# A change to a kernel

A Trainium2 kernel in raw Bass. Each change is traced through the code before it is run; then its result is given, and at the end why.

## The inputs

From the reference program:

~~~python
D_MODEL = 1024
BATCH = 1
SEQ = 1024
DEPTH = 1
CHUNK = 64
POOL_WIDTH = D_MODEL // 2
POOL_WINDOWS = (2, 4, 8, 16)
N_POOL_GROUPS = len(POOL_WINDOWS)
POOL_GROUP = POOL_WIDTH // N_POOL_GROUPS
ATTN_WIDTH = D_MODEL - POOL_WIDTH
HEAD_DIM = 64
N_HEADS = ATTN_WIDTH // HEAD_DIM
Q_BLOCK = 128
IN_WIDTH = POOL_WIDTH + 3 * ATTN_WIDTH + N_HEADS
N_EXPERTS = 32
TOP_K = 4
D_EXPERT = D_MODEL
SWIGLU_LIMIT = 7.0
SWIGLU_ALPHA = 1.702
EXPERT_BLOCK = 128
RMS_EPS = 1e-5
kernel_name = 'hybrid_pool_fox_moe_block'
_drawn_inputs = setup_inputs
def setup_inputs(seed: int = 0) -> dict:
    key = jax.random.key(seed)
    ks = jax.random.split(key, 16)
    f32 = jnp.float32
    L = DEPTH
    def nrm(k, shape, scale):
        return jax.random.normal(k, shape, f32) * scale
    return {
        'x': nrm(ks[0], (BATCH, SEQ, D_MODEL), 1.0),
        'g_mix': 1.0 + nrm(ks[1], (L, D_MODEL), 0.05),
        'w_in': nrm(ks[2], (L, D_MODEL, IN_WIDTH), D_MODEL ** -0.5),
        'b_forget': 2.0 + nrm(ks[3], (L, N_HEADS), 0.5),
        'w_pool': nrm(ks[4], (L, N_POOL_GROUPS, POOL_GROUP, POOL_GROUP), POOL_GROUP ** -0.5),
        'pool_scale': 1.0 + nrm(ks[5], (L, POOL_WIDTH), 0.1),
        'w_out': nrm(ks[6], (L, D_MODEL, D_MODEL), D_MODEL ** -0.5),
        'g_ffn': 1.0 + nrm(ks[7], (L, D_MODEL), 0.05),
        'w_router': nrm(ks[8], (L, D_MODEL, N_EXPERTS), D_MODEL ** -0.5),
        'b_router': nrm(ks[9], (L, N_EXPERTS), 0.01),
        'w_up': nrm(ks[10], (L, N_EXPERTS, D_MODEL, 2 * D_EXPERT), D_MODEL ** -0.5),
        'b_up': nrm(ks[11], (L, N_EXPERTS, 2 * D_EXPERT), 0.01),
        'w_down': nrm(ks[12], (L, N_EXPERTS, D_EXPERT, D_MODEL), D_EXPERT ** -0.5),
        'b_down': nrm(ks[13], (L, N_EXPERTS, D_MODEL), 0.01),
        'g_final': 1.0 + nrm(ks[14], (D_MODEL,), 0.05),
    }
def setup_inputs(seed=0):
    import zlib
    import numpy as np
    out = dict(_drawn_inputs(seed))
    spreads = {}
    factors = {'b_up': 8.0, 'b_down': 8.0}
    for name, (base, spread) in spreads.items():
        noise = np.random.default_rng([zlib.crc32(name.encode()), seed]).standard_normal(out[name].shape)
        drawn = base * np.exp(spread * noise) if base else spread * noise
        out[name] = __import__('jax').numpy.asarray(drawn.astype(out[name].dtype))
    for name, factor in factors.items():
        out[name] = (out[name] * factor).astype(out[name].dtype)
    return out
~~~

## The kernel

This version passes the check below. Parts that the changes do not touch are left out, as marked.

~~~python
from contextlib import ExitStack, nullcontext
import numpy as np
import concourse.bass as bass
from concourse import mybir
F32 = mybir.dt.float32
F32R = mybir.dt.float32r
BF16 = mybir.dt.bfloat16
I32 = mybir.dt.int32
U32 = mybir.dt.uint32
ALU = mybir.AluOpType
ACT = mybir.ActivationFunctionType
AX = mybir.AxisListType
P = 128
D = 1024
S = 1024
KT = D // P
# ... lines 17 to 29 left out
CW = 512
NCH = 6
SLOTS = 160
MAX_ITEMS = 57 + 4
ITEMS = 64
WIDTHS = (128, 136, 152, SLOTS)
NCLS = len(WIDTHS)
# ... lines 37 to 42 stand in the diff
    def take(self, name, shape, dt, at=None):
        size = 1
        for n in shape[1:]:
            size *= n
        size *= 2 if dt == BF16 else 4
        off = self.at if at is None else at
        if at is None:
            self.at += (size + 31) // 32 * 32
            assert self.at <= self.end, (name, self.at, self.end)
        return self.nc.alloc_sbuf_tensor_at(name, shape, dt, offset=off)
def build(nc, x, g_mix, w_in, b_forget, w_pool, pool_scale, w_out, g_ffn, w_router, b_router,
          w_up, b_up, w_down, b_down, g_final, ident_in, out):
    ctx = ExitStack()
    with ctx:
        def sem(name):
            return ctx.enter_context(nc.semaphore(name))
# ... lines 59 to 68 left out
        raw = [keep.take(f"weights{i}", [P, KT, CW], F32) for i in range(NCH)]
        raw_r = [keep.take(f"weights{i}_r", [P, KT, CW], F32R, at=raw_at + 4 * KT * CW * i) for i in range(NCH)]
# ... lines 71 to 82 left out
        psum = [ps[:, i * 512:(i + 1) * 512] for i in range(8)]
        psum2 = [ps[:, i * 1024:(i + 1) * 1024] for i in range(4)]
        s_raw = [sem(f"chunk_landed{i}") for i in range(NCH)]
        s_pd = sem("item_chunk_used")
# ... lines 87 to 90 left out
            return w[0, bass.ds(e, 1), :, c0:c0 + CW].rearrange("e (k p) n -> p (e k) n", p=P)
        def narrow_chunk(e, c):
# ... lines 93 to 98 stand in the diff
        w_out0 = w_out[0]
        pro_chunks = [cols(w_in0, PW + 2 * AW), cols(w_in0, 0), cols(w_in0, PW), cols(w_in0, PW + AW),
# ... lines 101 to 161 left out
        W_SLOT, HI_SLOT = (0, 2, 0, 2), (1, 3, 1, 3)
# ... lines 163 to 202 left out
        with nc.Block() as block:
            def w_round(act, c, q):
# ... lines 205 to 208 left out
                act.activation(quarter(raw_r[HI_SLOT[c]], q), quarter(raw[W_SLOT[c]], q), ACT.Copy).then_inc(s_va, 1)
            def w_rest(dve, c, q):
                dve.wait_ge(s_va, 4 * c + q + 1)
                dve.tensor_tensor(quarter(raw_r[W_SLOT[c]], q), quarter(raw[W_SLOT[c]], q),
                                  quarter(raw_r[HI_SLOT[c]], q).bitcast(F32), ALU.subtract).then_inc(s_vb, 1)
            def h_round(act, i):
                for b in range(2):
                    act.wait_ge(s_tr, 2 * i + b + 1)
                    act.activation(hT_r[:, 4 * b:4 * b + 4, i * P:(i + 1) * P],
                                   psum[4 + b][:].rearrange("p (k t) -> p k t", k=4), ACT.Copy).then_inc(s_hh, 1)
            def h_take_rest(dve, i):
                for b in range(2):
                    dve.wait_ge(s_hh, 2 * i + b + 1)
                    k, tok = slice(4 * b, 4 * b + 4), slice(i * P, (i + 1) * P)
                    dve.tensor_tensor(h_rest[:, k, tok], psum[4 + b][:].rearrange("p (k t) -> p k t", k=4),
                                      hT_r[:, k, tok].bitcast(F32), ALU.subtract).then_inc(s_hl, 1)
# ... lines 225 to 239 left out
            def _(sp):
# ... lines 241 to 244 left out
                for i in range(2, NT):
# ... lines 246 to 249 left out
                    if i == 3:
                        sp.dma_start(raw[W_SLOT[1]][:], pro_chunks[1]).then_inc(s_wi[1], 16)
# ... lines 252 to 259 left out
                sp.dma_start(raw[W_SLOT[2]][:], pro_chunks[2]).then_inc(s_wi[2], 16)
                sp.wait_ge(s_g, N_Q)
                sp.dma_start(raw[W_SLOT[3]][:], pro_chunks[3]).then_inc(s_wi[3], 16)
                for n in range(N_Q, GRP):
                    store(sp, n)
                    if n == N_Q + 12:
                        for slot in range(2):
                            sp.wait_ge(s_st[slot], stored_before(N_Q + slot + 4))
# ... lines 268 to 273 left out
            def _(pool):
# ... lines 275 to 293 left out
                for slot in range(4):
                    pool.wait_ge(s_st[slot], stored_before(8))
                for head in range(2):
                    load_v(pool, head, head)
            def evac(eng, n):
# ... lines 299 to 308 left out
                if n % 2 == 0:
                    eng.activation(dst, psum[n % 4][:], ACT.Copy).then_inc(s_ge[0], 1)
# ... lines 311 to 391 left out
            def _(dve):
# ... lines 393 to 440 left out
                for g in range(NG):
# ... lines 442 to 447 left out
                    src, w = u, 1
                    for lev in range(g + 1):
# ... lines 450 to 457 left out
                        src, w = dst, 2 * w
# ... lines 459 to 485 left out
            def _(pe):
# ... lines 487 to 513 left out
                def v_group(i):
# ... lines 515 to 517 left out
                    w, rest = raw_r[HI_SLOT[0]], raw_r[W_SLOT[0]]
# ... lines 519 to 565 left out
                for n in range(N_U, GRP):
# ... lines 567 to 570 left out
                    w, rest, f = raw_r[HI_SLOT[c]], raw_r[W_SLOT[c]], slice(t * P, (t + 1) * P)
# ... lines 572 to 627 left out
        def banks(n):
# ... lines 629 to 641 left out
        with nc.Block() as block:
# ... lines 643 to 660 left out
            def evac_pt(eng, j, n, parity):
                for tb, k0, blocks in banks(n):
# ... lines 663 to 667 left out
                    src = psum[5 + parity][:, 0:blocks * P].rearrange("p (k t) -> p k t", t=P)
# ... lines 669 to 673 left out
            def _(act):
# ... lines 675 to 689 left out
                with act.Fori(0, NH // 2) as j:
                    for n in range(QT):
# ... lines 692 to 701 left out
                        if n in (9, 13):
# ... lines 703 to 705 left out
                            act.activation(raw_r[half][:, q, :], raw[4 + half][:, q, :], ACT.Copy).then_inc(s_oh, 1)
                round_y(NH // 2 - 1, INNER)
            @block.vector
            def _(dve):
                dve.sem_inc(s_E[1], 1)
                dve.sem_inc(s_yl[OUTER], 1)
                dve.sem_inc(s_yl[INNER], 1)
                dve.sem_inc(s_Oy, 1)
# ... lines 714 to 727 left out
                def rest_y(j, part):
                    dve.wait_ge(s_yh[part], j + 1)
                    dve.tensor_tensor(four_tiles(ya_lo, j, part), psum[5 + part][:].rearrange("p (a b t) -> p a b t", a=2, b=2),
                                      four_tiles(ya_hi, j, part).bitcast(F32), ALU.subtract).then_inc(s_yl[part], 1)
                for n in (0, 1, 2):
                    neg_max(0, n)
                with dve.Fori(0, NH // 2) as j:
                    for n in range(QT):
# ... lines 736 to 749 left out
                        if n == 7:
                            dve.wait_ge(s_oh, 3 * j + 1)
                            dve.tensor_tensor(yp_lo[:, bass.ds(j, 1), :], ypool[:, bass.ds(j, 1), :],
                                              yp_hi[:, bass.ds(j, 1), :].bitcast(F32), ALU.subtract).then_inc(s_ol, 1)
                        if n in (11, 15):
# ... lines 755 to 757 left out
                            dve.tensor_tensor(raw_r[4 + half][:, q, :], raw[4 + half][:, q, :],
                                              raw_r[half][:, q, :].bitcast(F32), ALU.subtract).then_inc(s_ol, 1)
# ... lines 760 to 763 left out
            def _(pe):
                pe.sem_inc(s_T, 6)
                pe.sem_inc(s_O, 4)
# ... lines 767 to 896 left out
        tb_r = m.take("bias_table", [P, 2 * D], F32R)
# ... lines 898 to 910 left out
        part = m.take("last_part", [NE, ITEMS], F32)
# ... lines 912 to 915 left out
        N_CLS, N_ROW = 6, 21
        m = phase()
# ... lines 918 to 926 stand in the diff
        sg_at = m.at
        sg = m.take("glu_sigmoid", [P, 4, SLOTS], F32)
# ... lines 929 to 932 left out
        sgr = m.take("sigmoid_rows", [P, 512], F32, at=sg_at)
# ... lines 934 to 939 left out
        wh = [m.take(f"w_rounded{i}", [P, 2 * D], F32R, at=whi_at + 8 * D * i if i < 4 else WH4_AT) for i in range(5)]
# ... lines 941 to 952 left out
        selu = m.take("expert_select_up", [P, P], F32R)
# ... lines 954 to 968 left out
        BLK = (P, SLOTS - P)
# ... lines 970 to 977 left out
        s_xe = [sem("xg_even_done"), sem("xg_odd_done")]
# ... lines 979 to 981 left out
        s_eva = sem("down_evacuated")
        s_sg = sem("sigmoid_done")
        s_tm = sem("glu_lin_done")
        s_hf = sem("hidden_done")
        s_ua = sem("w_up_rounded")
# ... lines 987 to 993 stand in the diff
        s_uh = sem("hidden_r_done")
        s_ul = sem("hidden_rest_done")
# ... lines 996 to 998 left out
        s_bs = sem("expert_selects_done")
# ... lines 1000 to 1009 left out
        with nc.Block() as block:
# ... lines 1011 to 1025 left out
            def x_evac(eng, i, parity, blocks=2):
                for r in range(parity, 4, 2):
                    eng.wait_ge(s_xt, 4 * i + r + 1)
                    for b in range(blocks):
                        dst = xg[:, 2 * r:2 * r + 2, b * P:b * P + BLK[b]]
                        src = psum[4 + r][:, 2 * b * P:2 * (b + 1) * P].rearrange("p (k t) -> p k t", k=2)[:, :, 0:BLK[b]]
                        if parity == 0:
                            last = eng.activation(dst, src, ACT.Copy)
                        else:
                            last = eng.tensor_copy(dst, src)
                    last.then_inc(s_xe[parity], 1)
            @block.sync
            def _(sp):
# ... lines 1039 to 1052 left out
                for c in range(NCH):
# ... lines 1054 to 1056 left out
                    sp.dma_start(rows_of(raw[c], 2 if c < 4 else 4), narrow_chunk(e0, c)).then_inc(s_raw[c], 16)
                def next_chunks(i, narrow):
                    e = sp.value_load(tab[0:1, bass.ds(i + 1, 1)], min_val=0, max_val=NE - 1)
                    for c in range(NCH):
                        sp.wait_ge(s_pd, i * NCH + (c + 1))
                        if narrow:
                            sp.dma_start(rows_of(raw[c], 2 if c < 4 else 4), narrow_chunk(e, c)).then_inc(s_raw[c], 16)
                        else:
                            sp.dma_start(raw[c][:], item_chunk(e, c)).then_inc(s_raw[c], 16)
# ... lines 1066 to 1071 left out
                for i in range(NT):
                    if i % 4 == 0:
                        sp.wait_ge(s_pd, last * NCH + (1 + i // 4))
                    sp.dma_start(ac[i][:], acc_d[i * P:(i + 1) * P, :]).then_inc(s_fl[i // 4], 16)
                sp.wait_ge(s_pd, last * NCH + 3)
# ... lines 1077 to 1081 left out
            def _(pool):
# ... lines 1083 to 1130 left out
                pool.sem_inc(s_sd, 1)
# ... lines 1132 to 1139 left out
                with pool.Fori(0, n_items - 1) as i:
                    gather(i + 1)
                    pool.wait_ge(s_ye, 4 * i + 5)
                    pool.wait_ge(s_eva, 2 * i + 4)
# ... lines 1144 to 1149 left out
                    pool.sem_inc(s_sd, 1)
                pool.wait_ge(s_cur, n_items + 1)
                pool.wait_ge(s_pd, last * NCH + 3)
# ... lines 1153 to 1165 left out
            def _(act):
                def root(i):
# ... lines 1168 to 1172 left out
                    act.activation(tiny[:, 4:5], tiny[:, 3:4], ACT.Sqrt, bias=epsb[:], scale=1.0 / D).then_inc(s_xs, 1)
                def h2_t(i, b):
# ... lines 1175 to 1177 left out
                    act.activation(h2t[i % 2][:, 4 * b:4 * b + 4, :], psum[4 + b][:].rearrange("p (k t) -> p k t", k=4),
                                   ACT.Copy).then_inc(s_te, 1)
                def h2_rows(i):
                    act.wait_ge(s_xi, i + 1)
                    act.activation(h2r[i % 4][:], h2r[i % 4][:], ACT.Copy, scale=rst2[:, i:i + 1]).then_inc(s_h2, 1)
# ... lines 1183 to 1205 left out
                act.activation(tb_r[:, 0:D], bst[:, 0:D], ACT.Copy).then_inc(s_bh, 1)
                act.activation(tb_r[0:2 * NE, D:], bst[0:2 * NE, D:], ACT.Identity, bias=one[0:2 * NE, :]).then_inc(s_bh, 1)
                act.activation(tb_r[2 * NE:, D:], bst[2 * NE:, D:], ACT.Copy).then_inc(s_bh, 1)
                act.sem_inc(s_eva, 2)
                act.sem_inc(s_ye, 1)
# ... lines 1211 to 1213 left out
                def round_weights(i, c):
                    act.wait_ge(s_raw[c], 16 * i + 16)
                    for q in range(4):
                        act.activation(quarter(whi[c - 4], q), quarter(raw[c], q), ACT.Copy).then_inc(s_wa, 1)
                def round_hidden(i, part):
                    act.wait_ge(s_hf, 2 * i + part + 2)
                    act.activation(uh[:, 4 * part:4 * part + 4, :], hid[:, 4 * part:4 * part + 4, 0:P], ACT.Copy).then_inc(s_uh, 1)
# ... lines 1221 to 1226 left out
                def y_rest(item):
                    act.wait_ge(s_rd, 2 * item + 2)
                    for j in range(4):
                        q = slice(32 * j, 32 * j + 32)
                        last = act.activation(yr[1][0:32, 256 * j:256 * j + 256], psum[1][q, 0:256], ACT.Copy, scale=gc[q, 1:2])
                    return last
                def y_evac(i, w):
# ... lines 1234 to 1236 left out
                    for c in (4, 5):
                        act.wait_ge(s_pd, i * NCH + (c + 1))
                        for q in range(2):
                            last = act.activation(yr[0][:, (c - 4) * 512 + q * 256:(c - 4) * 512 + q * 256 + 256],
                                                  psum[2 * (c % 2)][:, q * 256:q * 256 + 256], ACT.Copy, scale=gc[:, 0:1])
                            if q == 0:
# ... lines 1243 to 1264 stand in the diff
                def select_down(i):
                    e = act.value_load(tab[0:1, bass.ds(i, 1)], min_val=0, max_val=NE - 1)
                    act.activation(selx[:], pme[:, bass.ds(e, 1)].to_broadcast([P, P]), ACT.Copy).then_inc(s_bs, 1)
                def sigmoid_rows(i, part):
                    if part == 0:
                        act.wait_ge(s_up, 5 * i + 2)
                    else:
                        act.wait_ge(s_pd, i * NCH + 4)
                    act.wait_ge(s_hf, 2 * i + part + 1)
                    act.activation(sgr[:], psum[part][:], ACT.Sigmoid, scale=ALPHA).then_inc(s_sg, 1)
                def hidden_round(i, part):
                    act.wait_ge(s_up, 5 * i + part + 4)
                    act.activation(uh[:, 4 * part:4 * part + 4, :], psum[6 + part][:].rearrange("p (k t) -> p k t", k=4),
                                   ACT.Copy).then_inc(s_uh, 1)
                def y_narrow(i):
                    act.wait_ge(s_sd, i + 1)
                    act.wait_ge(s_cur, i + 2)
                    for half in range(2):
                        act.wait_ge(s_rd, 2 * i + half + 1)
                        for q in range(2):
                            last = act.activation(yr[0][:, half * 512 + q * 256:half * 512 + q * 256 + 256],
                                                  psum[2 * half][:, q * 256:q * 256 + 256], ACT.Copy, scale=gc[:, 0:1])
                            if q == 0:
# ... lines 1288 to 1310 stand in the diff
                def item(i, w, blocks):
                    sigmoids(i, w)
# ... lines 1313 to 1315 left out
                def row_scale(source, j):
# ... lines 1317 to 1321 left out
                    act.activation(fs[:, NT + 2 + j:NT + 3 + j], fs[:, j:j + 1], ACT.Sqrt, bias=epsb[:],
                                   scale=1.0 / D).then_inc(s_fa2, 1)
                x_narrow(0)
# ... lines 1325 to 1332 stand in the diff
                    act.wait_ge(s_fl[i // 4], 64)
                    row_scale(ac[i][:], i)
# ... lines 1335 to 1342 left out
            def _(dve):
                step = [0]
                def done(ins):
                    step[0] += 1
                    ins.then_inc(s_dv, 1)
# ... lines 1348 to 1400 left out
                dve.tensor_tensor(ex[:], lg[:], top8[:, :, 0:1].to_broadcast([P, NT, NE]), ALU.subtract).then_inc(s_gl, 1)
                items = ioi[0:NE, :]
                count, over, rest = sm[:, 0:1], sm[:, 1:2], sm[:, 2:3]
# ... lines 1404 to 1427 left out
                done(dve.tensor_tensor(ina[:], ina[:], inb[:], ALU.subtract))
# ... lines 1429 to 1431 left out
                dve.scalar_tensor_tensor(out=row2[:, 1, :], in0=items, scalar=st[:, NCLS - 1:NCLS], in1=ina[:, NCLS - 1, :],
                                         op0=ALU.subtract, op1=ALU.mult)
                dve.tensor_scalar(row2[:, 0, :], tsum[:], ecol[:], None, ALU.mult)
                done(dve.tensor_tensor(part[:], tsum[:], ina[:, NCLS - 1, :], ALU.subtract))
# ... lines 1436 to 1438 left out
                done(dve.scalar_tensor_tensor(out=row2[:, 1, :], in0=row2[:, 1, :], scalar=float(SLOTS), in1=tsum[:],
                                              op0=ALU.mult, op1=ALU.subtract))
# ... lines 1441 to 1453 left out
                dve.sem_inc(s_tb, 1)
                def bias_tables():
# ... lines 1456 to 1461 left out
                    for r in (1, 3):
                        rest = slice(r * NE, (r + 1) * NE)
                        dve.tensor_tensor(tb_r[rest, 0:D], bst[rest, 0:D], tb_r[rest, 0:D].bitcast(F32), ALU.subtract)
                    rest = slice(NE, 2 * NE)
# ... lines 1466 to 1471 stand in the diff
                def position_col(i, blocks, steps=2):
                    slots = P if blocks == 1 else SLOTS
                    e = dve.value_load(tab[0:1, bass.ds(i, 1)], min_val=0, max_val=NE - 1)
                    dve.wait_ge(s_ip, i + 1)
                    dve.tensor_scalar(pcol[:].unsqueeze(2), posm[:, :, bass.ds(e, 1)], tbf[:, bass.ds(i, 1)], None,
                                      ALU.subtract).then_inc(s_pc, steps)
# ... lines 1478 to 1497 left out
                def weight_rest(i, c, quarters):
                    for q in quarters:
                        dve.wait_ge(s_wa, 8 * i + 4 * (c - 4) + q + 1)
                        dve.tensor_tensor(quarter(raw_r[c], q), quarter(raw[c], q), quarter(whi[c - 4], q).bitcast(F32),
                                          ALU.subtract).then_inc(s_wb, 1)
                def hidden_rest(i, part):
                    dve.wait_ge(s_uh, 2 * i + part + 1)
                    h = slice(4 * part, 4 * part + 4)
                    dve.tensor_tensor(ul[:, h, :], hid[:, h, 0:P], uh[:, h, :].bitcast(F32), ALU.subtract).then_inc(s_ul, 1)
                def evac(i, w, c, e):
                    dve.wait_ge(s_pd, i * NCH + (c + 1))
# ... lines 1509 to 1527 left out
                def gate_in(i):
                    e = dve.value_load(tab[0:1, bass.ds(i, 1)], min_val=0, max_val=NE - 1)
                    for b in range(2):
                        dve.wait_ge(s_rw[b], 16 * i + 16)
# ... lines 1532 to 1552 stand in the diff
                def lin_rows(i, part):
                    dve.wait_ge(s_up, 5 * i + 1 + 2 * part)
                    dve.tensor_scalar(lnr[:], psum[2 + part][:], LIMIT + 1.0, 1.0 - LIMIT, ALU.min, ALU.max).then_inc(s_evd, 2)
# ... lines 1556 to 1563 left out
                def hidden_t_rest(i, part):
                    dve.wait_ge(s_uh, 2 * i + part + 1)
                    h = slice(4 * part, 4 * part + 4)
                    dve.tensor_tensor(ul[:, h, :], psum[6 + part][:].rearrange("p (k t) -> p k t", k=4),
                                      uh[:, h, :].bitcast(F32), ALU.subtract).then_inc(s_ul, 1)
                def narrow(i, blocks):
                    position_col(i + 1, blocks, 1)
                    dve.wait_ge(s_ix, i + 1)
                    dve.tensor_copy(ixm[:], ixn[:]).then_inc(s_pc, 1)
# ... lines 1573 to 1580 stand in the diff
                    dve.wait_ge(s_gn, 2 * i + 2)
# ... lines 1582 to 1597 stand in the diff
                        piece_rest(i + 1, 0)
                        piece_rest(i + 1, 1)
# ... lines 1600 to 1611 left out
                x_rest(0)
                dve.wait_ge(s_rw[1], 16)
                dve.wait_ge(s_zy, 2)
                dve.wait_ge(s_bs, 1)
                piece_rest(0, 0)
                piece_rest(0, 1)
                def item(i, w, blocks):
# ... lines 1619 to 1622 left out
                    dve.tensor_copy(selx[:], pme[:, bass.ds(e, 1)].to_broadcast([P, P])).then_inc(s_bs, 2)
                    dve.wait_ge(s_sd, i + 1)
                    dve.wait_ge(s_ye, 4 * i + 1)
                    dve.wait_ge(s_eva, 2 * i + 2)
# ... lines 1627 to 1659 left out
                for half in range(2):
                    dve.wait_ge(s_pd, last * NCH + (half + 5))
# ... lines 1662 to 1667 left out
            def _(pe):
# ... lines 1669 to 1760 left out
                def group(i, w, c):
                    if c == 0:
                        pe.wait_ge(s_eva, 2 * i + 1)
                        pe.wait_ge(s_xe[0], 2 * i + 2)
                        pe.wait_ge(s_xe[1], 2 * i + 2)
                    elif c == 1:
                        pe.wait_ge(s_eva, 2 * i + 2)
                    else:
                        pe.wait_ge(s_evd, 4 * i + c - 1)
                    pe.wait_ge(s_raw[c], 16 * i + 16)
                    for t in range(4):
                        o = psum[2 * (c % 2) + t // 2][:, (t % 2) * w:(t % 2 + 1) * w]
                        for k in range(KT):
                            last = pe.matmul(o, raw[c][:, k, t * P:(t + 1) * P], xg[:, k, 0:w],
                                             start=(k == 0), stop=(k == KT - 1))
                    last.then_inc(s_pd, 1)
                def rest_product(i, part):
                    pe.wait_ge(s_hf, 2 * i + part + 2)
                    for k in range(4 * part, 4 * part + 4):
                        for j in range(4):
                            c, n = 4 + j // 2, 256 * (j % 2)
                            last = pe.matmul(psum[1][32 * j:32 * j + 32, 0:256], hid[:, k, P:], raw[c][:, k, n:n + 256],
                                             start=(k == 0), stop=False)
                    if part == 1:
                        for j in range(4):
                            last = pe.matmul(psum[1][32 * j:32 * j + 32, 0:256], selx[:, 0:32].bitcast(F32),
                                             tb_r[:, 256 * j:256 * j + 256].bitcast(F32), start=False, stop=True)
                    last.then_inc(s_rd, 1)
                def split_down(i, w, blocks, x_next):
                    for c in (4, 5):
                        pe.wait_ge(s_raw[c], 16 * i + 16)
                    pe.wait_ge(s_bs, 2 * i + 2)
                    for part in range(2):
# ... lines 1794 to 1797 left out
                        for c in (4, 5):
                            if part == 0:
                                pe.wait_ge(s_evd, 4 * i + c - 1)
                            for k in range(4 * part, 4 * part + 4):
                                if k % 2 == 0:
                                    pe.wait_ge(s_wa, 8 * i + 4 * (c - 4) + k // 2 + 1)
                                if part == 0 and x_next:
                                    x_transpose(k + 4 * (c - 4), blocks)
                                pe.matmul(psum[2 * (c % 2)][:], uh[:, k, :], whi[c - 4][:, k, :], start=(k == 0), stop=False)
# ... lines 1807 to 1813 stand in the diff
                            pe.matmul(o, selx[:], tb_r[:, (c - 4) * CW:(c - 3) * CW], start=False, stop=True).then_inc(s_pd, 1)
                def x_narrow(i):
                    for k in range(KT):
                        last = pe.transpose(psum[4 + k // 4][:, k % 4 * P:(k % 4 + 1) * P], rows[0][:, k * P:(k + 1) * P], ident[:])
                        if k % 4 == 3:
                            last.then_inc(s_xt, 2)
# ... lines 1820 to 1889 stand in the diff
                                pe.wait_ge(ready, 2 * i + part + 1)
                            for k in (2 * pair, 2 * pair + 1):
                                for half in range(2):
                                    w = wh[slot][:, k % 2 * D + half * 512:k % 2 * D + half * 512 + 512]
# ... lines 1894 to 1900 stand in the diff
                                             start=False, stop=False)
                        return last
# ... lines 1903 to 1908 left out
                    down_rest(1, 1).then_inc(s_pd, 1)
# ... lines 1910 to 1913 left out
                    pe.wait_ge(s_bs, 2 * i + 2)
                    for half in range(2):
                        last = down_rest(3, half)
                        if half == 1:
                            last.then_inc(s_pd, 1)
                        pe.matmul(psum[2 * half][:], selx[:], tb_r[:, half * 512:half * 512 + 512], start=False,
# ... lines 1920 to 1924 left out
                pe.sem_inc(s_ip, 1)
                pe.wait_ge(s_z, 3)
                index_product(0, 1)
                pe.wait_ge(s_tb, 1)
                ends = class_ends(pe)
# ... lines 1930 to 1936 stand in the diff
                    group(i, w, 0)
                    group(i, w, 1)
# ... lines 1939 to 1967 left out
~~~

## The check

Each version is built for the chip and then run in the instruction-level simulator with its race detector on. The run must end, and the outputs must be finite and agree with the reference within bounds. A version can fail by a data race, a semaphore race, a deadlock, NaN or inf, wrong values, a read of memory that it has not written, or a refusal by the build. The simulator fills memory that was never written with NaN and refuses most reads of bytes that still belong to an earlier tile.

## Change 1, to the kernel above

~~~diff
--- before.py
+++ after.py
@@ -37,6 +37,11 @@
 NFULL = 7
 NOBODY = 8192.0
 ROW = D + NE
+NATIVE = 0
+U_PIECES = KT - NATIVE
+AHEAD = 2
+PIECES = U_PIECES + 4
+SLOT = (0, 2, 1, 3, 0, 4, 1, 2, 0, 3, 1, 4)
 class Map:
     def __init__(self, nc, at, end):
         self.nc, self.at, self.end = nc, at, end
@@ -93,6 +98,14 @@
             if c < 4:
                 return w_up[0, bass.ds(e, 1), 2 * P * c:2 * P * (c + 1), :].rearrange("e (k p) n -> p (e k) n", p=P)
             return w_down[0, bass.ds(e, 1), 4 * P * (c - 4):4 * P * (c - 3), :].rearrange("e (k p) n -> p (e k) n", p=P)
+        def piece_of(buffers, j):
+            if j < U_PIECES:
+                k = j + NATIVE
+                return k // 2, rows_of(buffers[k // 2], 2)[:, k % 2, :]
+            c = 4 + (j - U_PIECES) // 2
+            return c, rows_of(buffers[c], 2)[:, (j - U_PIECES) % 2, :]
+        def before_in_slot(j):
+            return max(q for q in range(j - PIECES, j) if SLOT[q % PIECES] == SLOT[j])
         def rows_of(buffer, k):
             return buffer[:].rearrange("p k n -> p (k n)").rearrange("p (k n) -> p k n", k=k)
         w_in0 = w_in[0]
@@ -918,9 +931,8 @@
         m.at, m.end = moe_at, late_at
         WH4_AT = yp_at + 4 * (4 * S + 3 * D)
         xs_at = m.at
-        xh = m.take("x_rounded", [P, KT - 2, P], F32R)
-        xl = m.take("x_rest", [P, KT - 2, P], F32R)
-        xw = m.take("x_whole", [P, 2, P], F32)
+        xh = m.take("x_rounded", [P, U_PIECES, P], F32R)
+        xl = m.take("x_rest", [P, U_PIECES, P], F32R)
         xg = m.take("xg", [P, KT, SLOTS], F32, at=xs_at)
         gl_at = m.at
         gl = m.take("glu", [P, 4, SLOTS], F32)
@@ -987,7 +999,6 @@
         s_ub = sem("w_up_rest_done")
         s_fr = sem("rounded_weights_used")
         s_up = sem("up_bank_done")
-        s_xh = sem("x_first_rounded")
         s_wa = sem("w_down_rounded")
         s_wb = sem("w_down_rest_done")
         s_rd = sem("rest_products")
@@ -1243,22 +1254,25 @@
                                 last.then_inc(s_ye, 2)
                         last.then_inc(s_eva, 1)
                 def round_piece(i, j):
-                    act.wait_ge(s_fr, 10 * i + j + 1)
-                    if j < 6:
-                        act.wait_ge(s_raw[1 + j // 2], 16 * i + 16)
-                        src = rows_of(raw[1 + j // 2], 2)[:, j % 2, :]
-                        act.activation(wh[j % 5][:], src, ACT.Copy).then_inc(s_ua, 1)
+                    c, src = piece_of(raw, j)
+                    n = before_in_slot(j)
+                    act.wait_ge(s_fr, PIECES * i + PIECES + n + 1)
+                    if n % PIECES < U_PIECES:
+                        act.wait_ge(s_ub, U_PIECES * (i + n // PIECES + 1) + n % PIECES + 1)
                     else:
-                        d = 4 + (j - 6) // 2
-                        act.wait_ge(s_raw[d], 16 * i + 16)
-                        src = rows_of(raw[d], 2)[:, j % 2, :]
-                        act.activation(wh[j % 5][:], src, ACT.Copy).then_inc(s_wa, 2)
+                        act.wait_ge(s_wb, 8 * (i + n // PIECES + 1) + 2 * (n % PIECES - U_PIECES + 1))
+                    act.wait_ge(s_raw[c], 16 * i + 16)
+                    ins = act.activation(wh[SLOT[j]][:], src, ACT.Copy)
+                    if j < U_PIECES:
+                        ins.then_inc(s_ua, 1)
+                    else:
+                        ins.then_inc(s_wa, 2)
                 def x_narrow(i):
                     act.wait_ge(s_xt, 4 * i + 2)
-                    act.activation(xw[:], psum[4][:, 0:2 * P].rearrange("p (k t) -> p k t", k=2), ACT.Copy).then_inc(s_xe[0], 1)
-                    act.activation(xh[:, 0:2, :], psum[4][:, 2 * P:].rearrange("p (k t) -> p k t", k=2), ACT.Copy).then_inc(s_xh, 1)
+                    act.activation(xh[:, 0:4 - NATIVE, :], psum[4][:, NATIVE * P:].rearrange("p (k t) -> p k t", k=4 - NATIVE),
+                                   ACT.Copy).then_inc(s_xe[0], 1)
                     act.wait_ge(s_xt, 4 * i + 4)
-                    act.activation(xh[:, 2:, :], psum[5][:].rearrange("p (k t) -> p k t", k=4), ACT.Copy).then_inc(s_xe[0], 1)
+                    act.activation(xh[:, 4 - NATIVE:, :], psum[5][:].rearrange("p (k t) -> p k t", k=4), ACT.Copy).then_inc(s_xe[0], 1)
                 def select_up(i):
                     e = act.value_load(tab[0:1, bass.ds(i, 1)], min_val=0, max_val=NE - 1)
                     act.activation(selu[:], pmu[:, bass.ds(e, 1)].to_broadcast([P, P]), ACT.Copy).then_inc(s_bs, 1)
@@ -1288,23 +1302,23 @@
                                 last.then_inc(s_ye, 2)
                         last.then_inc(s_eva, 1)
                 def narrow(i, blocks):
-                    for j in range(2, 7):
+                    for j in range(AHEAD, U_PIECES + 1):
                         round_piece(i, j)
                     act.wait_ge(s_pd, i * NCH + 2)
                     select_down(i)
                     if blocks == 1:
                         select_up(i + 1)
+                    round_piece(i, U_PIECES + 1)
                     sigmoid_rows(i, 0)
+                    round_piece(i, U_PIECES + 2)
+                    sigmoid_rows(i, 1)
                     hidden_round(i, 0)
-                    sigmoid_rows(i, 1)
-                    round_piece(i, 7)
-                    round_piece(i, 8)
+                    round_piece(i, U_PIECES + 3)
                     hidden_round(i, 1)
-                    round_piece(i, 9)
                     if blocks == 1:
                         x_narrow(i + 1)
-                        round_piece(i + 1, 0)
-                        round_piece(i + 1, 1)
+                        for j in range(AHEAD):
+                            round_piece(i + 1, j)
                     y_narrow(i)
                     if blocks == 2:
                         x_evac(act, i + 1, 0, blocks)
@@ -1325,8 +1339,8 @@
                 act.wait_ge(s_bt, 1)
                 act.activation(s7[:], one[:], ACT.Sigmoid, scale=LIMIT * ALPHA)
                 select_up(0)
-                round_piece(0, 0)
-                round_piece(0, 1)
+                for j in range(AHEAD):
+                    round_piece(0, j)
                 act.wait_ge(s_zy, 2)
                 by_width(act, ends, narrow, item)
                 for i in range(NT):
@@ -1466,6 +1480,8 @@
                     done(dve.scalar_tensor_tensor(out=tb_r[rest, D:], in0=bst[rest, D:], scalar=1.0,
                                                   in1=tb_r[rest, D:].bitcast(F32), op0=ALU.add, op1=ALU.subtract))
                     dve.sem_inc(s_bt, 1)
+                dve.sem_inc(s_ub, U_PIECES)
+                dve.sem_inc(s_wb, 8)
                 dve.sem_inc(s_cur, 1)
                 dve.sem_inc(s_hf, 1)
                 dve.memset(gn[:], 0.0).then_inc(s_gn, 1)
@@ -1532,21 +1548,19 @@
                     dve.wait_ge(s_cur, i + 1)
                     dve.tensor_copy(gn[:, 0:1], rows[0][:, bass.ds(e + D, 1)]).then_inc(s_gn, 2)
                 def x_rest(i):
-                    dve.wait_ge(s_xh, i + 1)
-                    dve.tensor_tensor(xl[:, 0:2, :], psum[4][:, 2 * P:].rearrange("p (k t) -> p k t", k=2),
-                                      xh[:, 0:2, :].bitcast(F32), ALU.subtract).then_inc(s_xe[1], 1)
+                    dve.wait_ge(s_xe[0], 2 * i + 1)
+                    dve.tensor_tensor(xl[:, 0:4 - NATIVE, :], psum[4][:, NATIVE * P:].rearrange("p (k t) -> p k t", k=4 - NATIVE),
+                                      xh[:, 0:4 - NATIVE, :].bitcast(F32), ALU.subtract).then_inc(s_xe[1], 1)
                     dve.wait_ge(s_xe[0], 2 * i + 2)
-                    dve.tensor_tensor(xl[:, 2:, :], psum[5][:].rearrange("p (k t) -> p k t", k=4),
-                                      xh[:, 2:, :].bitcast(F32), ALU.subtract).then_inc(s_xe[1], 1)
+                    dve.tensor_tensor(xl[:, 4 - NATIVE:, :], psum[5][:].rearrange("p (k t) -> p k t", k=4),
+                                      xh[:, 4 - NATIVE:, :].bitcast(F32), ALU.subtract).then_inc(s_xe[1], 1)
                 def piece_rest(i, j):
-                    c = 1 + j // 2
-                    if j < 6:
-                        dve.wait_ge(s_ua, 6 * i + j + 1)
+                    if j < U_PIECES:
+                        dve.wait_ge(s_ua, U_PIECES * i + j + 1)
                     else:
-                        dve.wait_ge(s_wa, 8 * i + 2 * (j - 5))
-                    rest = rows_of(raw_r[c], 2)[:, j % 2, :]
-                    ins = dve.tensor_tensor(rest, rows_of(raw[c], 2)[:, j % 2, :], wh[j % 5][:].bitcast(F32), ALU.subtract)
-                    if j < 6:
+                        dve.wait_ge(s_wa, 8 * i + 2 * (j - U_PIECES + 1))
+                    ins = dve.tensor_tensor(piece_of(raw_r, j)[1], piece_of(raw, j)[1], wh[SLOT[j]][:].bitcast(F32), ALU.subtract)
+                    if j < U_PIECES:
                         ins.then_inc(s_ub, 1)
                     else:
                         ins.then_inc(s_wb, 2)
@@ -1573,8 +1587,8 @@
                     piece_rest(i, 2)
                     piece_rest(i, 3)
                     index(i + 1, blocks)
-                    piece_rest(i, 4)
-                    piece_rest(i, 5)
+                    for j in range(4, U_PIECES):
+                        piece_rest(i, j)
                     dve.wait_ge(s_sd, i + 1)
                     dve.wait_ge(s_ye, 4 * i + 1)
                     dve.wait_ge(s_eva, 2 * i + 2)
@@ -1582,16 +1596,16 @@
                     dve.wait_ge(s_pc, 3 * i + 5)
                     dve.tensor_copy(ixc[:], ixm[:])
                     dve.tensor_copy(gc[:], gn[:]).then_inc(s_cur, 1)
+                    piece_rest(i, U_PIECES)
                     lin_rows(i, 0)
-                    piece_rest(i, 6)
                     hidden_rows(i, 0)
+                    piece_rest(i, U_PIECES + 1)
                     hidden_t_rest(i, 0)
                     lin_rows(i, 1)
                     hidden_rows(i, 1)
-                    piece_rest(i, 7)
+                    piece_rest(i, U_PIECES + 2)
                     hidden_t_rest(i, 1)
-                    piece_rest(i, 8)
-                    piece_rest(i, 9)
+                    piece_rest(i, U_PIECES + 3)
                     if blocks == 1:
                         gate_in(i + 1)
                         x_rest(i + 1)
@@ -1807,7 +1821,7 @@
                                 pe.matmul(psum[2 * (c % 2)][:], ul[:, k, :], whi[c - 4][:, k, :], start=False, stop=False)
                     for c, part in ((4, 0), (5, 0), (4, 1), (5, 1)):
                         o = psum[2 * (c % 2)][:]
-                        pe.wait_ge(s_wb, 8 * i + 4 * part + 2 * (c - 3))
+                        pe.wait_ge(s_wb, 8 * (i + 1) + 4 * part + 2 * (c - 3))
                         for k in range(4 * part, 4 * part + 4):
                             pe.matmul(o, uh[:, k, :], raw_r[c][:, k, :], start=False, stop=False)
                         if part == 1:
@@ -1820,70 +1834,72 @@
                 def narrow(i, blocks):
                     def n_of(bank):
                         return slice(bank * 512, bank * 512 + 512)
-                    def up(bank, x, w, stop=False):
-                        return pe.matmul(psum[bank][:], x, w, start=False, stop=stop)
-                    pe.wait_ge(s_raw[0], 16 * i + 16)
+                    def up(bank, x, w, start=False, stop=False):
+                        return pe.matmul(psum[bank][:], x, w, start=start, stop=stop)
+                    def bias(bank):
+                        up(bank, selu[:], tb_r[:, n_of(bank)], start=True)
+                    def up_rounded(k, *banks):
+                        j = k - NATIVE
+                        pe.wait_ge(s_ua, U_PIECES * i + j + 1)
+                        for x in (xh, xl):
+                            for bank in banks:
+                                last = up(bank, x[:, j, :], wh[SLOT[j]][:, n_of(bank)])
+                        return last
+                    def up_rest(k, *banks):
+                        j = k - NATIVE
+                        pe.wait_ge(s_ub, U_PIECES * (i + 1) + j + 1)
+                        for bank in banks:
+                            last = up(bank, xh[:, j, :], piece_of(raw_r, j)[1][:, n_of(bank)], stop=(k == KT - 1))
+                        return last
+                    pe.wait_ge(s_bs, 2 * i + 1)
                     pe.wait_ge(s_xe[0], 2 * i + 1)
-                    for bank in (1, 3, 0, 2):
-                        if bank % 2 == 0:
-                            pe.wait_ge(s_eva, 2 * i + 1 + bank // 2)
+                    pe.wait_ge(s_xe[1], 2 * i + 1)
+                    for banks in ((1, 3), (0, 2)):
+                        for bank in banks:
+                            if bank % 2 == 0:
+                                pe.wait_ge(s_eva, 2 * i + 1 + bank // 2)
+                            bias(bank)
                         for k in range(2):
-                            last = pe.matmul(psum[bank][:], xw[:, k, :], rows_of(raw[0], 2)[:, k, n_of(bank)],
-                                             start=(k == 0), stop=False)
-                    last.then_inc(s_pd, 1)
-                    pe.wait_ge(s_bs, 2 * i + 1)
-                    for bank in range(4):
-                        up(bank, selu[:], tb_r[:, n_of(bank)])
-                    pe.wait_ge(s_xh, i + 1)
-                    pe.wait_ge(s_xe[1], 2 * i + 1)
+                            last = up_rounded(k, *banks)
+                            if banks == (0, 2):
+                                last.then_inc(s_fr, 1)
+                    up_rest(0, 0, 1, 2, 3)
+                    up_rest(1, 0, 1, 2, 3).then_inc(s_pd, 1)
                     index_product(i + 1, blocks)
-                    for k in (2, 3):
-                        pe.wait_ge(s_ua, 6 * i + k - 1)
-                        for x in (xh, xl):
-                            for bank in range(4):
-                                last = up(bank, x[:, k - 2, :], wh[k - 2][:, n_of(bank)])
-                        last.then_inc(s_fr, 1)
-                    for k in (2, 3):
-                        pe.wait_ge(s_ub, 6 * i + k - 1)
-                        for bank in range(4):
-                            last = up(bank, xh[:, k - 2, :], rows_of(raw_r[1], 2)[:, k - 2, n_of(bank)])
-                    last.then_inc(s_pd, 1)
+                    up_rounded(2, 0, 1, 2, 3).then_inc(s_fr, 1)
+                    up_rounded(3, 0, 1, 2, 3).then_inc(s_fr, 1)
+                    up_rest(2, 0, 1, 2, 3)
+                    up_rest(3, 0, 1, 2, 3).then_inc(s_pd, 1)
                     pe.wait_ge(s_xe[0], 2 * i + 2)
                     pe.wait_ge(s_xe[1], 2 * i + 2)
-                    def up_rounded(bank):
+                    up_rounded(4, 0, 1, 2, 3).then_inc(s_fr, 1)
+                    up_rounded(5, 0, 1, 2, 3).then_inc(s_fr, 1)
+                    up_rounded(6, 2, 0)
+                    up_rounded(7, 2, 0)
+                    for bank in (2, 0):
                         for k in range(4, KT):
-                            if bank == 2:
-                                pe.wait_ge(s_ua, 6 * i + k - 1)
-                            up(bank, xh[:, k - 2, :], wh[(k - 2) % 5][:, n_of(bank)])
-                            last = up(bank, xl[:, k - 2, :], wh[(k - 2) % 5][:, n_of(bank)])
-                        return last
-                    def up_rest(bank):
-                        for k in range(4, KT):
-                            if bank == 2:
-                                pe.wait_ge(s_ub, 6 * i + k - 1)
-                            last = up(bank, xh[:, k - 2, :], rows_of(raw_r[k // 2], 2)[:, k % 2, n_of(bank)], stop=(k == KT - 1))
-                            if bank == 1 and k % 2 == 1:
-                                last.then_inc(s_pd, 1)
-                        return last
+                            last = up_rest(k, bank)
+                        last.then_inc(s_up, 1)
+                    up_rounded(6, 3, 1).then_inc(s_fr, 1)
+                    up_rounded(7, 3, 1).then_inc(s_fr, 1)
+                    for k in range(4, KT):
+                        last = up_rest(k, 3)
+                    last.then_inc(s_up, 1)
+                    for k in range(4, KT):
+                        last = up_rest(k, 1)
+                        if k % 2 == 1:
+                            last.then_inc(s_pd, 1)
                     def hidden_transposes(part):
                         pe.wait_ge(s_hf, 2 * i + part + 2)
                         for t in range(4):
                             last = pe.transpose(psum[6 + part][:, t * P:(t + 1) * P], hdr[part][:, t * P:(t + 1) * P], ident[:])
                         last.then_inc(s_up, 1)
-                    up_rounded(2)
-                    up_rounded(0)
-                    up_rest(2).then_inc(s_up, 1)
-                    up_rest(0).then_inc(s_up, 1)
-                    up_rounded(3)
-                    up_rest(3).then_inc(s_up, 1)
-                    up_rounded(1).then_inc(s_fr, 4)
                     hidden_transposes(0)
-                    up_rest(1)
                     if blocks == 1:
                         x_rows_ready(i + 1)
                         x_narrow(i + 1)
                     def down_rounded(pair):
-                        slot, part = (6 + pair) % 5, pair // 2
+                        slot, part = SLOT[U_PIECES + pair], pair // 2
                         pe.wait_ge(s_wa, 8 * i + 2 * pair + 2)
                         for u, ready in ((uh, s_uh), (ul, s_ul)):
                             if pair % 2 == 0:
@@ -1894,7 +1910,7 @@
                                     last = pe.matmul(psum[2 * half][:], u[:, k, :], w, start=(u is uh and k == 0), stop=False)
                         last.then_inc(s_fr, 1)
                     def down_rest(pair, half):
-                        pe.wait_ge(s_wb, 8 * i + 2 * pair + 2)
+                        pe.wait_ge(s_wb, 8 * (i + 1) + 2 * pair + 2)
                         rest = rows_of(raw_r[4 + pair // 2], 4)
                         for k in (2 * pair, 2 * pair + 1):
                             last = pe.matmul(psum[2 * half][:], uh[:, k, :], rest[:, k % 4, half * 512:half * 512 + 512],
@@ -1930,7 +1946,7 @@
                 n_items = ends[-1]
                 pe.wait_ge(s_rw[0], 16)
                 pe.wait_ge(s_ix, 1)
-                pe.sem_inc(s_fr, 5)
+                pe.sem_inc(s_fr, PIECES)
                 x_narrow(0)
                 pe.wait_ge(s_bt, 1)
                 def item(i, w, blocks):
~~~

### Trace

1. The diff in order.
 - Constants: U_PIECES = 8, AHEAD = 2, PIECES = 12 and a 12-entry SLOT.
 - New `piece_of` and `before_in_slot`.
 - `xh`, `xl` grow to 8 blocks; `xw` and `s_xh` go.
 - ACT: `round_piece`, `x_narrow`, `narrow` and the prologue are changed.
 - DVE: `sem_inc(s_ub, 8)` and `sem_inc(s_wb, 8)`; `x_rest`, `piece_rest`, `narrow`.
 - PE: `s_wb` thresholds shift by 8; the up product is rewritten over banks 0 to 3; `s_fr` is seeded with 12.

2. Slot table, by hand. `before_in_slot` gives 0→-4 (piece 8), 1→-5 (7), 2→-2 (10), 3→-3 (9), 4→0, 5→-1 (11), 6→2, 7→1, 8→4, 9→3, 10→6, 11→5. PE increments `s_fr` once per piece, in piece order: 0,1 in the (0,2) pass, then 2,3, 4,5, 6,7 in the (3,1) pass, then pairs 0 to 3. With seed 12, piece n of item i is used at 12i+12+n+1, which is the wait. At i=0 pieces 0 and 1 ask for 9 and 8, below 12. At i=1 piece 0 asks for 21, which is pair 0 of item 0.

3. The DVE reader of each slot. For n=-5 the wait is `s_ub` ≥ 8i+8, that is 8 at i=0 (the seed) and 16 at i=1 (all of item 0). For n=-4 it is `s_wb` ≥ 8i+2; at i=1 that is 10, the seed plus piece 8's two. For n=4, `s_ub` ≥ 8(i+1)+5. The seeds come from DVE, earlier in its own stream than every other increment of those semaphores. The printed PE waits, `8 * (i + 1) + 2 * pair + 2` and the one in `split_down`, both carry the seed. Wide items add 8 to `s_wb` by quarters, so the count holds.

4. Does ACT stall for ever? `round_piece(i, 6)` needs PE's `up_rounded(2)`, which comes after `index_product(i + 1)`. DVE starts `narrow` with `position_col(i + 1)`, and pieces 0 and 1 were subtracted in the previous tail. Piece 8 needs `s_fr` 12i+17, from `up_rounded(4)`, and DVE's piece 4; ACT rounded 4 and 5 earlier. `wait_ge(s_pd, i * NCH + 2)` is met after `up_rest(3)`. Piece 10 needs 12i+19, `up_rounded(6, 3, 1)`, behind rests 4 to 7 on banks 2 and 0; those need only pieces ACT already rounded. Nothing in this part closes a cycle.

5. The lower half. DVE does piece 8, `lin_rows(i, 0)`, `hidden_rows(i, 0)`, piece 9, `hidden_t_rest(i, 0)`. ACT does piece 9, sigmoid 0, piece 10, sigmoid 1, `hidden_round(i, 0)`. Sigmoid 1 needs `s_hf` 2i+2 from `hidden_rows(i, 0)`, which needs sigmoid 0: available. `hidden_round(i, 0)` needs `s_up` 5i+4, from `hidden_transposes(0)`, after bank 1. Beside the load of chunk 5, piece 11 needs only pieces 5 of `s_fr` and `s_ub`. Lines 1903 to 1908 are left out; the places of the remaining PE steps there are not seen, but piece 11 does not depend on pairs 0 to 3. The chain runs forward.

6. Bank accumulation. `bias(bank)` has `start=True` and covers all 512 columns; everything later has start False, and `up_rest(7)` has stop. The Trainium skill says on its PSUM page that the first matmul of a group clears the bits of its whole bank; each bank holds one group here. Banks 0 and 2 wait for `s_eva` 2i+1 and 2i+2. Banks 1 and 3 were read by sigmoid 1 and `lin_rows` 1, which precede the `s_hf` that the second hidden transposes waited for. `s_up` goes bank 2, 0, 3, transposes 0, 1, matching waits 5i+1, +2, +3, +4, +5.

7. Chunk release. `s_pd` rises after rests of k=1, 3, then bank 1's k=5 and k=7, then twice in the down part. Bank 1 comes last, so chunks 2 and 3 are then unread. ACT and DVE accesses to the chunk precede through `s_ua` and `s_ub`. The removed PE wait on `s_raw[0]` is replaced by ACT's wait in `round_piece`.

8. x operands. ACT copies psum[4] with `s_xe[0]` 2i+1; DVE subtracts from psum[4] only after that, while ACT goes to psum[5], a different bank. DVE reads psum[5] after 2i+2. PE waits for both semaphores. Each rises by two per item, as in `x_evac`. Rewriting `xh` for i+1 waits for `s_xt`, issued by PE after all its up matmuls; the skill's TensorE page says matmuls complete in program order.

9. `selu` is rewritten after `s_pd` 6i+2; its readers, the biases, are now earlier still. `s_bs` 2i+1 is the matching count.

10. Narrow to wide: whi[0] is wh[0] and wh[1], and wh[1] now holds piece 10, pair 2, whereas chunk 4 is released at `down_rest(1, 1)`. Could `round_weights(i, 4)` overwrite wh[1] under pair 2? On ACT, `y_narrow` first waits `s_rd` 2i+2, the end of the second half's product, which follows pair 2 and its rest. The increment is in left-out lines, but ACT then reads psum[2] as finished output, so it must stand last. `xg` overlaps `xh` and `xl`; its writers wait for `s_xt` of the later item.

11. Prologue. Piece 1 now goes to wh[2] rather than wh[1] ahead of `act.wait_ge(s_zy, 2)`. What `s_zy` protects is left out, as is anything else sharing wh[2]'s bytes. The write is behind PE's `s_fr` seed (after `s_rw[0]`, `s_ix`) and ACT's `s_bt`. No printed line shows an unfinished reader there; the point remains a doubt.

12. Space and shapes. `xh`+`xl` take 8192 bytes against 7168 before with `xw`: 1 KiB more; the total cannot be formed from the print. Piece views are [P, 2048], as are the wh tiles, and `xw` and `s_xh` have no printed use left. F32R operands pair with F32R in every up product.

13. Weighing: counts, slot reuse, banks and chunk release agree. The riskiest new access is the early write of wh[2]; in steady state it is ACT rewriting slots under DVE, closed by the `s_ub`/`s_wb` waits of `round_piece`. A pass is expected, with a residual risk of a race in the prologue, or of the 1 KiB.

Verdict before the run: it passes the check (chance of passing: 77 in 100).

### Result

The version passed the check. It also gave the right result on a Trainium2 chip.

## Why change 1 passed

A near version failed with a data race:

~~~text
RaceCondition: Single-core race (core 0)
WRITE(w_rounded0_3014) without proper synchronization with prior op READ(w_rounded0_3014) which is DVE instruction #509, but this WRITE is only synchronized with DVE instructions through #507.
Prior Instruction I-4662 : DVE TensorTensor wait:S[w_up_rounded]>=1 out=[dt.float32r@weights0_r_55_set:[[4096, 128], [1, 2048]]] in=[dt.float32@weights0_49_set:[[4096, 128], [1, 2048]], dt.float32@w_rounded0_3014_set:[[2048, 128], [1, 2048]]] op=AluOpType.subtract  update:S[w_up_rest_done]++1
[cut]
~~~

From that version to this one (the hunks that bear on the fault; 2 others are left out):

~~~diff
--- before.py
+++ after.py
@@ -105,7 +105,6 @@
             c = 4 + (j - U_PIECES) // 2
             return c, rows_of(buffers[c], 2)[:, (j - U_PIECES) % 2, :]
-        def slot_free(i, j):
-            n = max(q for q in range(j - PIECES, j) if SLOT[q % PIECES] == SLOT[j])
-            return PIECES * i + n + 1 + PIECES
+        def before_in_slot(j):
+            return max(q for q in range(j - PIECES, j) if SLOT[q % PIECES] == SLOT[j])
         def rows_of(buffer, k):
             return buffer[:].rearrange("p k n -> p (k n)").rearrange("p (k n) -> p k n", k=k)
@@ -1257,5 +1256,10 @@
                 def round_piece(i, j):
                     c, src = piece_of(raw, j)
-                    act.wait_ge(s_fr, slot_free(i, j))
+                    n = before_in_slot(j)
+                    act.wait_ge(s_fr, PIECES * i + PIECES + n + 1)
+                    if n % PIECES < U_PIECES:
+                        act.wait_ge(s_ub, U_PIECES * (i + n // PIECES + 1) + n % PIECES + 1)
+                    else:
+                        act.wait_ge(s_wb, 8 * (i + n // PIECES + 1) + 2 * (n % PIECES - U_PIECES + 1))
                     act.wait_ge(s_raw[c], 16 * i + 16)
                     ins = act.activation(wh[SLOT[j]][:], src, ACT.Copy)
@@ -1477,4 +1481,6 @@
                                                   in1=tb_r[rest, D:].bitcast(F32), op0=ALU.add, op1=ALU.subtract))
                     dve.sem_inc(s_bt, 1)
+                dve.sem_inc(s_ub, U_PIECES)
+                dve.sem_inc(s_wb, 8)
                 dve.sem_inc(s_cur, 1)
                 dve.sem_inc(s_hf, 1)
@@ -1842,5 +1848,5 @@
                     def up_rest(k, *banks):
                         j = k - NATIVE
-                        pe.wait_ge(s_ub, U_PIECES * i + j + 1)
+                        pe.wait_ge(s_ub, U_PIECES * (i + 1) + j + 1)
                         for bank in banks:
                             last = up(bank, xh[:, j, :], piece_of(raw_r, j)[1][:, n_of(bank)], stop=(k == KT - 1))
~~~

The easiest place to break is reuse of `wh[0]`. `SLOT` gives it to pieces 0, 4 and 8, and each piece has two readers: PE in `up_rounded` (for piece 8, `down_rounded`) and DVE in `piece_rest`.

The near version waited only on `s_fr`. For piece 4 of item 0 that is 13, which PE raises at `up_rounded(0, ...)` after waiting on `s_ua`, before any `s_ub` wait. The message names DVE's read of `w_rounded0` with `w_up_rounded` >= 1, which is piece 0 of item 0. The overwriting instruction is cut from the message; it is likely piece 4's rounding.

The passing version adds `act.wait_ge(s_ub, ...)`: n = 0 gives 8·1 + 0 + 1 = 9, the seed of 8 plus piece 0's increment. `dve.sem_inc(s_ub, U_PIECES)` and `dve.sem_inc(s_wb, 8)` cover item 0's first uses (piece 1 waits on `s_ub`, pieces 0, 2, 3 and 5 on `s_wb`), and `up_rest` moved its threshold to `U_PIECES * (i + 1) + j + 1`.

The rule comes from the message and the code: a rewrite needs order after every reader. The Trainium skill's overview says engines synchronise only through semaphores.

In the old kernel piece 5 also waited only on `s_fr`. There `index_product(i + 1, blocks)` stood before the rounded matmuls and likely waited on a later DVE instruction; its body is left out. The near version on the chip: not run.

The trace in hindsight. The forecast was right. Step 3 decided it: the `s_ub` and `s_wb` waits order each rewrite after DVE's read, and its values recount, among them 8 and 16 for piece 1, 10 for piece 0 of item 1 and 8(i+1)+5 for piece 8. Step 2's slot table agrees too, piece 4 following piece 0. Step 5 left the order inside the down product open, step 10 inferred the increment of `s_rd`, and step 11 left the early write of `wh[2]` as a doubt; these rested on left-out lines. The simulator pass shows no race there in that run, and the chip run gave the right result.

To carry over. When a change reorders the use of rotating buffers, check that each rewrite waits for every engine that reads the old content, not only for the matmul consumer, and recount seeded thresholds at every waiter.
